# A change to a kernel

A Trainium2 kernel in Tile. Each change is traced through the code before it is run; then its result is given, and at the end why.

## The inputs

From the reference program:

~~~python
D_MODEL = 1024
BATCH = 1
SEQ = 1024
DEPTH = 1
CONV_WIDTH = 512
CONV_K = 3
N_HEADS = 8
HEAD_DIM = 64
ATTN_WIDTH = N_HEADS * HEAD_DIM
Q_BLOCK = 128
N_GROUPS = 4
EXPERTS_PER_GROUP = 8
N_EXPERTS = N_GROUPS * EXPERTS_PER_GROUP
TOP_K_IN_GROUP = 2
D_EXPERT = 256
EPS = 1e-6
IN_COLS = 3 * CONV_WIDTH + 3 * ATTN_WIDTH + N_HEADS + 2 * D_MODEL
kernel_name = "hybrid_shortconv_fox_hmoe_block"
_drawn_inputs = setup_inputs
def setup_inputs(seed: int = 0) -> dict:
    key = jax.random.key(seed)
    ks = jax.random.split(key, 22)
    f32 = jnp.float32
    L = DEPTH
    def nrm(k, shape, scale):
        return jax.random.normal(k, shape, f32) * scale
    return {
        "x": nrm(ks[0], (BATCH, SEQ, D_MODEL), 1.0),
        "c": nrm(ks[1], (BATCH, D_MODEL), 1.0),
        "w_ada": nrm(ks[2], (L, D_MODEL, 6 * D_MODEL), 0.5 * D_MODEL ** -0.5),
        "b_ada": nrm(ks[3], (L, 6 * D_MODEL), 0.02),
        "norm1_w": 1.0 + nrm(ks[4], (L, D_MODEL), 0.02),
        "w_in": nrm(ks[5], (L, D_MODEL, IN_COLS), D_MODEL ** -0.5),
        "b_forget": 4.0 + nrm(ks[6], (L, N_HEADS), 0.5),
        "conv_w": nrm(ks[7], (L, CONV_K, CONV_WIDTH), CONV_K ** -0.5),
        "q_norm_w": 1.0 + nrm(ks[8], (L, HEAD_DIM), 0.02),
        "k_norm_w": 1.0 + nrm(ks[9], (L, HEAD_DIM), 0.02),
        "w_out_conv": nrm(ks[10], (L, CONV_WIDTH, D_MODEL), CONV_WIDTH ** -0.5),
        "w_out_attn": nrm(ks[11], (L, ATTN_WIDTH, D_MODEL), ATTN_WIDTH ** -0.5),
        "w_o": nrm(ks[12], (L, D_MODEL, D_MODEL), D_MODEL ** -0.5),
        "norm2_w": 1.0 + nrm(ks[13], (L, D_MODEL), 0.02),
        "w_router_group": nrm(ks[14], (L, D_MODEL, N_GROUPS), D_MODEL ** -0.5),
        "b_router_group": nrm(ks[15], (L, N_GROUPS), 0.01),
        "w_router_expert": nrm(ks[16], (L, D_MODEL, N_EXPERTS), D_MODEL ** -0.5),
        "b_router_expert": nrm(ks[17], (L, N_EXPERTS), 0.01),
        "w_gate": nrm(ks[18], (L, N_EXPERTS, D_MODEL, D_EXPERT), D_MODEL ** -0.5),
        "w_up": nrm(ks[19], (L, N_EXPERTS, D_MODEL, D_EXPERT), D_MODEL ** -0.5),
        "w_down": nrm(ks[20], (L, N_EXPERTS, D_EXPERT, D_MODEL), D_EXPERT ** -0.5),
    }
def setup_inputs(seed=0):
    import zlib
    import numpy as np
    out = dict(_drawn_inputs(seed))
    spreads = {}
    factors = {'norm1_w': 5.763,
     'b_forget': 43.936,
     'q_norm_w': 64.0,
     'k_norm_w': 64.0,
     'norm2_w': 28.457,
     'b_router_group': 200.0,
     'b_router_expert': 64.0}
    for name, (base, spread) in spreads.items():
        noise = np.random.default_rng([zlib.crc32(name.encode()), seed]).standard_normal(out[name].shape)
        drawn = base * np.exp(spread * noise) if base else spread * noise
        out[name] = __import__('jax').numpy.asarray(drawn.astype(out[name].dtype))
    for name, factor in factors.items():
        out[name] = (out[name] * factor).astype(out[name].dtype)
    return out
~~~

## The kernel

This version passes the check below. Parts that the changes do not touch are left out, as marked.

~~~python
from contextlib import ExitStack, contextmanager
import numpy as np
import concourse.bacc as bacc
import concourse.bass as bass
import concourse.tile as tile
from concourse import mybir
from concourse.bass import ds
from concourse.bass_utils import run_bass_kernel_spmd
from concourse.masks import make_identity
F32 = mybir.dt.float32
F32R = mybir.dt.float32r
BF16 = mybir.dt.bfloat16
# ... lines 13 to 17 left out
PSUM = bass.MemoryType.PSUM
DRAM = bass.MemoryType.DRAM
P = 128
D = 1024
S = 1024
KC = D // P
TB = S // P
NH = 8
DH = 64
NE = 32
# ... lines 28 to 43 left out
def plan_room():
    fill = [t for t, n in RAW_ROOM for _ in range(n)]
    ring = [t for t in fill if t not in SPLIT_ROOM]
    free = [(0.0, t) for t, n in SPLIT_ROOM.items() if t not in fill for _ in range(n)]
    pairs, split, done = [], 0.0, 10.0
    for i in range(NCHUNK):
        if piece_of(i) in WHOLE:
            done += 4 / 3
            if i < len(fill) and fill[i] in SPLIT_ROOM:
                free.append((done, fill[i]))
            continue
        got = []
        for _ in range(2):
            got.append(min(free))
            free.remove(got[-1])
        split = max(split, got[-1][0]) + 1
        done = max(done + 1, split + 2 / 3)
        if i < len(fill) and fill[i] in SPLIT_ROOM:
            free.append((split, fill[i]))
        for _, t in got:
            free.append((done, t))
            pairs.append(t)
    return fill, ring, pairs
class Builder:
    def __init__(self, tc, a, out):
        self.tc, self.nc, self.a, self.out = tc, tc.nc, a, out
    def split(self, shape, src, lo_eng=None):
        nc = self.nc
        pool, tag, bufs = self.rawp
        raw = pool.tile(shape, F32, name=tag, tag=tag, bufs=bufs)
        nc.sync.dma_start(out=raw, in_=src)
        hi = self.wp.tile(shape, F32R, name="wphi", tag="wphi", bufs=4)
        lo = self.wp.tile(shape, F32R, name="wplo", tag="wplo", bufs=4)
        nc.scalar.activation(hi, raw, AF.Copy)
        (lo_eng or nc.vector).tensor_tensor(out=lo, in0=raw, in1=hi.bitcast(F32), op=ALU.subtract)
        return hi, lo
# ... lines 80 to 92 left out
    def build(self):
        tc, nc = self.tc, self.nc
        with ExitStack() as ctx:
            self.const = ctx.enter_context(tc.tile_pool(name="const", bufs=1))
            self.dram = ctx.enter_context(tc.tile_pool(name="scr", bufs=1, space=DRAM))
            self.setup()
            self.hp = tc.alloc_tile_pool(name="hp", bufs=4, side="left", reuse_waits="tile")
            self.hT = []
            for th in range(2):
                hi = self.hp.tile([P, KC, 512], F32R, name=f"hhi{th}", tag="H")
                lo = self.hp.tile([P, KC, 512], F32R, name=f"hlo{th}", tag="H")
                self.hT.append((hi, lo))
# ... lines 105 to 112 left out
    def setup(self):
        nc, c, a = self.nc, self.const, self.a
        self.ident = c.tile([P, P], F32, name="ident")
        make_identity(nc, self.ident)
# ... lines 117 to 130 left out
        nc.vector.tensor_copy(self.identb, self.ident)
# ... lines 132 to 151 left out
        self.d_f = d.tile([NH, S], F32, name="d_f")
# ... lines 153 to 161 left out
    def silu_c(self, pool):
# ... lines 163 to 166 left out
        nc.scalar.activation(sg, cb, AF.Sigmoid)
# ... lines 168 to 170 left out
    def load_wa(self, which, idx):
        n = self.a[which].shape[-1]
        return [self.split([P, 2, n], self.a[which][idx, k2]) for k2 in range(4)]
    def start(self):
        tc, nc, a = self.tc, self.nc, self.a
        self.wp = tc.alloc_tile_pool(name="wp", bufs=4, side="right", reuse_waits="tile")
        self.sgp = tc.alloc_tile_pool(name="sgp", bufs=1, side="right", reuse_waits="tile")
        self.stage_tile = self.sgp.tile([P, 4 * (S + 2)], F32, name="stage", tag="pa0")
        self.qvp = tc.alloc_tile_pool(name="qvp", bufs=1, side="right", reuse_waits="tile")
        self.rawp = (self.qvp, "waraw", 1)
        with tc.tile_pool(name="st", bufs=1, side="left", reuse_waits="tile") as sp, \
                tc.tile_pool(name="stps", bufs=8, space=PSUM, reuse_waits="tile") as pp:
# ... lines 183 to 190 left out
            xs, ada, ws, accs = [], {}, [], []
            def load_x(n):
                for tb in range(len(xs), len(xs) + n):
                    src = a["x"][tb * P:(tb + 1) * P, :]
                    if tb < 4:
                        xs.append(self.stage(tb, D))
                        nc.sync.dma_start(out=xs[tb], in_=src)
                    else:
                        xs.append(ld(src))
            rs = []
            def factors(pair):
# ... lines 202 to 205 left out
                rs.append(self.rstd(sp, ss, 2, 1.0 / D, f"x{pair}"))
            def norm(pair):
                r = rs[pair]
                for b in range(2):
# ... lines 210 to 212 left out
                    for q in range(2):
                        ps = pp.tile([P, 512], F32, name="stp", tag="stp")
                        for j in range(4):
                            nc.tensor.transpose(ps[:, j * P:(j + 1) * P],
                                                x[:, (4 * q + j) * P:(4 * q + j + 1) * P], self.ident)
                        dst = xnT[:, 4 * q:4 * q + 4, tb * P:(tb + 1) * P]
                        src = ps.rearrange("p (j t) -> p j t", j=4)
                        if q == 0:
                            nc.scalar.activation(dst, src, AF.Copy)
# ... lines 222 to 224 left out
            def load_w(kc):
                ada[kc] = [ld(a["w_ada"][blk]) for blk in (8 + kc, kc)]
                if kc % 2 == 0:
                    ws.append(self.split([P, 2, 392], a["w_q0"][0, kc // 2],
                                         lo_eng=nc.vector if kc < 2 else nc.gpsimd))
            def modulation(kc):
                for wt, blk in zip(ada[kc], (8 + kc, kc)):
# ... lines 232 to 234 left out
            def first(kc, th):
                hi, lo = self.hT[th]
                h = xnT[:, kc, th * 512:(th + 1) * 512]
                nc.scalar.activation(h, h, AF.Identity, scale=g1[:, kc:kc + 1], bias=self.mod[:, kc:kc + 1])
                nc.scalar.activation(hi[:, kc, :], h, AF.Copy)
                eng = nc.vector if th else nc.gpsimd
                eng.tensor_tensor(out=lo[:, kc, :], in0=h, in1=hi[:, kc, :].bitcast(F32), op=ALU.subtract)
                w = ws[kc // 2]
                for tb in range(4 * th, 4 * th + 4):
                    if kc == 0:
                        accs.append(pp.tile([P, 512], F32, name="stp", tag="stp"))
                    self.mm3(accs[tb][:, 0:392], tb, kc, w[0][:, kc % 2, :], w[1][:, kc % 2, :])
            for step in START.split():
# ... lines 248 to 251 left out
            self.z = self.qvp.tile([P, TB, NH], F32, name="z")
# ... lines 253 to 258 left out
    def mm3(self, ps, tb, kc, wh, wl):
        nc = self.nc
        hi, lo = self.hT[tb // 4]
        sl = slice((tb % 4) * P, (tb % 4 + 1) * P)
        nc.tensor.matmul(ps, hi[:, kc, sl], wh, start=(kc == 0), stop=False)
        nc.tensor.matmul(ps, hi[:, kc, sl], wl, start=False, stop=False)
        nc.tensor.matmul(ps, lo[:, kc, sl], wh, start=False, stop=(kc == KC - 1))
# ... lines 266 to 269 left out
    def qkv_evac(self, tb, ps):
        nc = self.nc
        nc.scalar.activation(self.qk[tb // 4][:, tb % 4, :], ps[:, 0:256], AF.Copy)
        vp = ps[:, 256:384].rearrange("p (h d) -> p h d", h=2)
        nc.scalar.activation(self.v[:, tb, :, 0:DH], vp, AF.Copy)
        nc.vector.tensor_tensor(out=self.v[:, tb, :, DH:P], in0=vp, in1=self.v[:, tb, :, 0:DH].bitcast(F32),
                                op=ALU.subtract)
    def forget(self):
        nc, ap = self.nc, self.atp
        n = NH * TB
        z = self.z.rearrange("p t h -> p (t h)")
        buf = ap.tile([P, S], F32, name="fgt", tag="p7")
        t = {k: buf[:, i * n:(i + 1) * n] for i, k in enumerate(("a", "e", "s", "t", "p", "lf", "tot", "f"))}
# ... lines 283 to 295 left out
        ps = self.aps.tile([P, 512], F32, name="fps", tag="T", bufs=2)
        nc.tensor.matmul(ps[:, 0:n], self.tri, t["lf"], start=True, stop=True)
        nc.tensor.matmul(ps[:, n:2 * n], self.ones, t["lf"], start=True, stop=True)
        tot = t["tot"].rearrange("p (t h) -> p t h", h=NH)
        nc.vector.memset(tot[:, 0, :], 0.0)
        for tb in range(1, TB):
            nc.vector.tensor_tensor(out=tot[:, tb, :], in0=ps[:, n + NH * tb - NH:n + NH * tb], in1=tot[:, tb - 1, :],
                                    op=ALU.add)
        nc.vector.tensor_tensor(out=t["f"], in0=ps[:, 0:n], in1=t["tot"], op=ALU.add)
        pt = self.aps.tile([P, 512], F32, name="fpt", tag="T", bufs=2)
        nc.tensor.transpose(pt[0:n, 0:P], t["f"], self.ident)
        fr = ap.tile([n, P], F32, name="fgr", tag="y")
        nc.scalar.activation(fr, pt[0:n, 0:P], AF.Copy)
        for tb in range(TB):
            nc.sync.dma_start(out=self.d_f[:, tb * P:(tb + 1) * P], in_=fr[tb * NH:(tb + 1) * NH, :])
# ... lines 311 to 314 left out
    def qk_begin(self):
        ap = self.atp
        self.q1 = [ap.tile([P, S], F32R, name="q1", tag="q1", bufs=3) for _ in range(2)]
        self.k12 = [ap.tile([P, 2, S], F32R, name="k12", tag="k12", bufs=3) for _ in range(2)]
    def qk_finish(self, th):
        nc, ap, q1, k12 = self.nc, self.atp, self.q1, self.k12
        st = self.qk[th]
        sq = self.stage(2 + th, S).rearrange("p (t c) -> p t c", t=4)
        nc.gpsimd.tensor_tensor(out=sq, in0=st, in1=st, op=ALU.mult)
        ss = ap.tile([P, 16], F32, name="ssq", tag="ssq", bufs=2)
        nc.vector.tensor_reduce(ss, sq.rearrange("p t (g d) -> p (t g) d", d=DH), axis=AX.X, op=ALU.add)
        r = self.rstd(ap, ss, 16, 1.0 / DH, "qk")
        sv = st.rearrange("p t (g d) -> p (t g) d", d=DH)
        nc.vector.tensor_tensor(out=sv, in0=sv, in1=r.unsqueeze(2).to_broadcast([P, 16, DH]), op=ALU.mult)
        cs = slice(th * 512, (th + 1) * 512)
        for which, wv in ((0, self.wq), (1, self.wk)):
            ps = self.aps.tile([P, 512], F32, name="qkT", tag="T", bufs=2)
            for t in range(4):
                nc.tensor.transpose(ps[:, t * P:(t + 1) * P], st[:, t, which * P:(which + 1) * P], self.ident)
            for j in range(2):
                own = slice(j * DH, (j + 1) * DH)
                oth = slice((1 - j) * DH, (2 - j) * DH)
                if which == 0:
                    hi, lo = q1[j][own, cs], q1[j][oth, cs]
                else:
                    hi, lo = k12[j][own, 0, cs], k12[j][own, 1, cs]
                nc.scalar.activation(hi, ps[own, :], AF.Copy, scale=wv[own, :])
                nc.vector.scalar_tensor_tensor(lo, ps[own, :], wv[own, :], hi.bitcast(F32),
                                               op0=ALU.mult, op1=ALU.subtract)
        for j in range(2):
# ... lines 345 to 350 stand in the diff
        for g in range(2):
            prob = []
            for i in range(4 * g, 4 * g + 4):
                n = (i + 1) * P
                m = ap.tile([P, 2], F32, name="m", tag="m", bufs=4)
                su = ap.tile([P, 1], F32, name="su", tag="su", bufs=4)
                pr = ap.tile([P, n], F32, name=f"p{i}", tag=f"p{i}", bufs=1)
                for b, c0 in enumerate(range(0, n, 512)):
                    w = min(512, n - c0)
                    sps = pp.tile([P, 512], F32, name="sps", tag="S", bufs=3)
                    diag = c0 + 512 >= n
                    wm = max(256, w)
                    for part in range(2):
                        nc.tensor.matmul(sps[:, 0:wm], q1[:, i * P:(i + 1) * P], k12[:, part, c0:c0 + wm],
                                         start=(part == 0), stop=(part == 1 and not diag))
                    if diag:
                        nc.tensor.matmul(sps[:, w - P:w], self.identb, self.maskb, start=False, stop=True)
                    nc.vector.tensor_tensor_reduce(out=pr[:, c0:c0 + w], in0=sps[:, 0:w], in1=fk[:, c0:c0 + w],
                                                   scale=1.0, scalar=m[:, 0:1] if b else 3.0e38, op0=ALU.add,
                                                   op1=ALU.min, accum_out=m[:, b:b + 1])
                nc.scalar.activation(pr, pr, AF.Exp, bias=m[:, b:b + 1], scale=-1.0, accum_out=su)
# ... lines 372 to 393 stand in the diff
            eng = nc.gpsimd if h == NH - 1 else nc.sync
# ... lines 395 to 400 stand in the diff
            if hp > 0:
                w = self.load_wa("w_qkv", hp - 1)
                self.qkv_begin()
                self.qk_begin()
                for tb in range(TB):
                    ps = self.aps.tile([P, 512], F32, name="qkvp", tag="A", bufs=2)
                    for kc in range(KC):
                        wh, wl = w[kc // 2]
                        self.mm3(ps[:, 0:384], tb, kc, wh[:, kc % 2, :], wl[:, kc % 2, :])
                    self.qkv_evac(tb, ps)
                    if tb % 4 == 3:
                        self.qk_finish(tb // 4)
            else:
                self.qk_begin()
                self.forget()
                for th in range(2):
                    self.qk_finish(th)
            self.conv(hp)
# ... lines 419 to 426 stand in the diff
    def projT(self, ps, th, w):
        nc = self.nc
        hi, lo = self.hT[th]
        for kc in range(KC):
            wh, wl = w(kc)
            nc.tensor.matmul(ps, wh, hi[:, kc, :], start=(kc == 0), stop=False)
            nc.tensor.matmul(ps, wh, lo[:, kc, :], start=False, stop=False)
            nc.tensor.matmul(ps, wl, hi[:, kc, :], start=False, stop=(kc == KC - 1))
    def conv(self, cc):
        nc = self.nc
        w = self.load_wa("w_conv", cc)
        u, r = self.stage(2, S + 2), self.stage(3, S)
        nc.vector.memset(u[:, 0:2], 0.0)
        for m in range(3):
            for th in range(2):
                ps = self.aps.tile([P, 512], F32, name="cps", tag="A", bufs=2)
                self.projT(ps, th, lambda kc: tuple(x[:, kc % 2, m * P:(m + 1) * P] for x in w[kc // 2]))
                us = u[:, 2 + th * 512:2 + (th + 1) * 512]
                if m == 0:
                    nc.scalar.activation(us, ps, AF.Copy)
                elif m == 1:
                    nc.vector.tensor_tensor(out=us, in0=ps, in1=us, op=ALU.mult)
                else:
                    rs = r[:, th * 512:(th + 1) * 512]
                    nc.vector.tensor_tensor(out=rs, in0=ps, in1=rs, op=ALU.mult)
                    nc.sync.dma_start(out=self.d_ya[cc * P:(cc + 1) * P, th * 512:(th + 1) * 512], in_=rs)
            if m == 1:
                nc.scalar.activation(r, u[:, 0:S], AF.Copy, scale=self.cw[:, cc, 0:1])
# ... lines 455 to 457 left out
    def load_y(self, src, th, hi, lo, pool, tag, bufs):
        nc = self.nc
        sv = src.rearrange("(k p) t -> p k t", p=P)
        for k in (0, 2):
            raw = pool.tile([P, 2, 512], F32, name="yraw", tag=tag, bufs=bufs)
            nc.sync.dma_start(out=raw, in_=sv[:, k:k + 2, th * 512:(th + 1) * 512])
            nc.scalar.activation(hi[:, k:k + 2, :], raw, AF.Copy)
            nc.vector.tensor_tensor(out=lo[:, k:k + 2, :], in0=raw, in1=hi[:, k:k + 2, :].bitcast(F32),
                                    op=ALU.subtract)
        return hi, lo
    def proj_y(self, ps, y, wt, c0):
        nc = self.nc
        for k in range(4):
            wh, wl = (x[:, k, c0:c0 + P] for x in wt)
            nc.tensor.matmul(ps, wh, y[0][:, k, :], start=(k == 0), stop=False)
            nc.tensor.matmul(ps, wh, y[1][:, k, :], start=False, stop=False)
            nc.tensor.matmul(ps, wl, y[0][:, k, :], start=False, stop=(k == 3))
    def conv_out(self):
        nc, a = self.nc, self.a
        self.pa0 = self.stage_tile[:, 0:KC * 512].rearrange("p (k t) -> p k t", k=KC)
        hi = self.qvp.tile([P, 4, 512], F32R, name="yhi", tag="v", bufs=2)
        lo = self.atp.tile([P, 4, 512], F32R, name="ylo", tag="k12", bufs=3)
        y = self.load_y(self.d_ya, 0, hi, lo, self.wp, "wplo", 4)
        for dc in range(KC):
            wt = self.split([P, 4, P], a["w_oc"][dc // 2][:, :, dc % 2 * P:(dc % 2 + 1) * P])
            ps = self.aps.tile([P, 512], F32, name="ops", tag="A", bufs=2)
            self.proj_y(ps, y, wt, 0)
# ... lines 485 to 498 stand in the diff
        mg = tc.alloc_tile_pool(name="mg", bufs=1, side="right", reuse_waits="tile")
        self.mgp = mg
        row = [mg.tile([P, D], F32, name="row", tag="row", bufs=2) for _ in range(2)]
        pa = [self.pa0, mg.tile([P, KC, 512], F32, name="pa1", tag="pa1")]
        self.rawp = (mg, "wpraw", 3)
        self.opp = tc.alloc_tile_pool(name="opp", bufs=4, space=PSUM, side="right", reuse_waits="tile")
        pp = tc.alloc_tile_pool(name="cps", bufs=2, space=PSUM, reuse_waits="tile")
        def load_y(src, th, pool, tag, bufs):
            parts = [cp.tile([P, 4, 512], F32R, name=n, tag=n, bufs=2) for n in ("yhi", "ylo")]
            return self.load_y(src, th, *parts, pool, tag, bufs)
        def conv_out(dp):
            wt = self.split([P, 4, 256], a["w_oc"][dp])
            for sub in range(2):
                ps = pp.tile([P, 512], F32, name="paps", tag="paps")
                self.proj_y(ps, ya, wt, sub * P)
                nc.scalar.activation(pa[1][:, 2 * dp + sub, :], ps, AF.Copy)
        self.cb2 = cp.tile([P, D], F32, name="cb2")
        nc.sync.dma_start(out=self.cb2, in_=self.d_c.to_broadcast([P, D]))
        self.gate1 = cp.tile([P, D], F32, name="gate1")
        wo = []
        for th in range(2):
            wt = None
            if th == 1:
                half = self.begin_wo(0)
            for dc in range(KC):
                gates = self.gates0 if (th, dc) == (0, 0) else []
                for gi in range(0 if gates else 2):
                    w = self.split([P, KC, P], a["w_g"][dc, gi])
                    ps = pp.tile([P, 512], F32, name="gps", tag="gps")
                    self.projT(ps, th, lambda kc: (w[0][:, kc, :], w[1][:, kc, :]))
                    sg = cp.tile([P, 512], F32, name="sg", tag="sg", bufs=4)
                    nc.scalar.activation(sg, ps, AF.Sigmoid)
                    gates.append(sg)
# ... lines 532 to 534 left out
                if dc % 2 == 0:
                    wt = self.split([P, 4, 256], a["w_oa"][dc // 2])
                ps = pp.tile([P, 512], F32, name="paps", tag="paps")
# ... lines 538 to 544 left out
                if th == 0 and 1 <= dc <= 4:
                    conv_out(dc - 1)
                if (th, dc) == (0, 6):
                    yb.append(load_y(self.d_yb, 1, mg, "wpraw", 3))
                n0 = 16 + 2 * (8 * th + dc)
                self.ada2(cp, pp, row, n0, n0 + 2)
                if th == 1 and dc % 2 == 1:
                    wo.append(self.load_wo(half, 0, len(wo)))
# ... lines 553 to 555 left out
        pp.release()
        self.out_proj(pa, row, wo)
        self.opp.release()
    def begin_wo(self, half):
        return [self.hp.tile([P, 4, D], F32R, name=f"wo{part}{half}", tag="H") for part in ("hi", "lo")]
    def load_wo(self, parts, half, k):
        nc = self.nc
        hi, lo = (t[:, k, :] for t in parts)
        pool, tag, bufs = (self.mgp, "wpraw", 3) if k < 3 else (self.wp, "wphi", 4)
# ... lines 565 to 567 left out
        nc.scalar.activation(hi, raw, AF.Copy)
        nc.vector.tensor_tensor(out=lo, in0=raw, in1=hi.bitcast(F32), op=ALU.subtract)
        return hi, lo
    def ada2(self, cp, pp, row, n0, n1):
        nc, a = self.nc, self.a
        for blk in range(n0, n1):
# ... lines 574 to 582 left out
            pt = pp.tile([KC, P], F32, name="rowps", tag="paps")
            nc.tensor.transpose(pt, m, self.ident)
# ... lines 585 to 590 left out
    def out_proj(self, pa, row, wo):
        tc, nc, a = self.tc, self.nc, self.a
        shift2, g2 = row
        with ExitStack() as ctx:
            dp = ctx.enter_context(tc.tile_pool(name="dp", bufs=2, side="right", reuse_waits="tile"))
            pp = ctx.enter_context(tc.tile_pool(name="dps", bufs=2, space=PSUM, reuse_waits="tile"))
            self.out_init = []
            def prepare(tb):
# ... lines 599 to 601 left out
                nc.scalar.activation(mh, src, AF.Copy)
                nc.vector.tensor_tensor(out=ml, in0=src, in1=mh.bitcast(F32), op=ALU.subtract)
# ... lines 604 to 606 left out
            def product(o, lhs, which, kc, cs, start=False, stop=False):
                return nc.tensor.matmul(o[cs.start][:, 0:cs.stop - cs.start], lhs[:, kc, :], wo[kc][which][:, cs],
                                        start=start, stop=stop)
            def low(mh, ml, o, cols=halves):
                for cs in cols:
                    o[cs.start] = self.opp.tile([P, 512], F32, name="ops")
                for kc in range(KC):
                    for cs in cols:
                        done = product(o, mh, 1, kc, cs, start=(kc == 0))
                return done
            def high(mh, ml, o, cols=halves, parts=(0, 1)):
                for lhs in [(mh, ml)[i] for i in parts]:
                    for kc in range(KC):
                        for cs in cols:
                            done = product(o, lhs, 0, kc, cs, stop=(lhs is ml and kc == KC - 1))
# ... lines 622 to 626 left out
            def transposed(x, cs, b, xTh, xTl):
                ps = pp.tile([P, 512], F32, name="xT")
                ks = range(cs.start // P, cs.stop // P)
                for j, kc in enumerate(ks):
                    turned = nc.tensor.transpose(ps[:, j * P:(j + 1) * P], x[:, kc * P:(kc + 1) * P], self.ident)
                pv = ps[:, 0:len(ks) * P].rearrange("p (j t) -> p j t", j=len(ks))
                dh, dl = (t[:, ks[0]:ks[-1] + 1, b * P:(b + 1) * P] for t in (xTh, xTl))
                copied = nc.scalar.activation(dh, pv, AF.Copy)
                low = nc.vector.tensor_tensor(out=dl, in0=pv, in1=dh.bitcast(F32), op=ALU.subtract)
                return copied, turned, low
            def logits(rps, cs, b, xTh, xTl):
                for kc in range(cs.start // P, cs.stop // P):
                    for w, t in enumerate((xTh, xTl)):
# ... lines 640 to 643 left out
            def last_pair(before):
                xTh = dp.tile([P, KC, 256], F32R, name="xTh", bufs=1)
                xTl = dp.tile([P, KC, 256], F32R, name="xTl", bufs=1)
                rps = pp.tile([P, 512], F32, name="rps", tag="rps")
                rs, xs, ms, sums = [], [], [], []
                def begin(b):
                    x = dp.tile([P, D], F32, name="xr")
                    self.x_last = nc.sync.dma_start(out=x, in_=a["x"][(6 + b) * P:(7 + b) * P, :])
                    xs.append(x)
                    ms.append(prepare(6 + b))
                    sums.append(dp.tile([P, 3], F32, name="ss3"))
# ... lines 655 to 657 left out
                def turned(b, cs):
                    with self.in_order() as order:
                        copied, last, low = transposed(xs[b], cs, b, xTh, xTl)
                        order(last)
                    return copied, low
                def routed(b, cs):
                    with self.in_order() as order:
                        order(logits(rps, cs, b, xTh, xTl))
                def scale(b, n):
                    x, ss = xs[b], sums[b]
                    self.out_init.append(nc.scalar.dma_start(out=self.out[(6 + b) * P:(7 + b) * P, :], in_=x))
                    for i in range(1, n):
                        nc.vector.tensor_tensor(out=ss[:, 0:1], in0=ss[:, 0:1], in1=ss[:, i:i + 1], op=ALU.add)
                    rs.append(self.rstd(dp, ss[:, 0:1], 1, 1.0 / D, f"d{b}"))
# ... lines 672 to 676 left out
                with self.in_order() as order:
                    order(low(*ms[1], ends[:2]))
                for q, cs in enumerate(halves):
                    added(0, q, cs)
                    behind, _ = turned(0, cs)
                    with self.in_order() as order:
                        order(high(*ms[1], ends[:1], (q,)))
                scale(0, 2)
                added(1, 0, ends[0])
                with self.in_order() as order:
                    order(high(*ms[1], ends[1:2]))
                with self.in_order() as order, tc.issue_after(behind.ins):
                    order(next(before))
# ... lines 690 to 692 left out
                _, split = turned(1, ends[0])
                added(1, 1, ends[1])
                with tc.issue_after(split.ins):
# ... lines 696 to 702 left out
                own = self.route(dp, pp, 3, None, None, rs, rps)
                next(own)
                with self.in_order() as order:
                    low(*ms[1], ends[2:])
                    order(high(*ms[1], ends[2:]))
                turned(1, ends[1])
                added(1, 2, ends[2])
                copied, split = turned(1, ends[2])
                scale(1, 3)
                with tc.issue_after(split.ins):
# ... lines 713 to 715 left out
                with self.in_order() as order, tc.issue_after(behind.ins):
                    order(next(before))
                    done = next(before)
                    self.route_weights(self.choice_weights(*done[0:1], *done[2:7])[0], *done)
                dead = self.opp.tile([P, 512], F32, name="ops")
                with self.in_order() as order:
                    order(self.warm(dead, 22))
                choice = next(own)
                zeroed = self.zero_rows(copied)
                with tc.issue_after(zeroed.ins):
                    val, last = self.choice_weights(*choice)
                with tc.issue_after(stored.ins):
                    self.raw_fill("H0")
                with tc.issue_after(self.chosen.ins):
                    nc.vector.scalar_tensor_tensor(u, u, rs[1], shift2, op0=ALU.mult, op1=ALU.add)
                stored = nc.sync.dma_start(out=self.d_h2[7 * P:8 * P, :], in_=u)
                with self.in_order() as order, tc.issue_after(last.ins):
                    order(next(own))
                with self.in_order() as order:
                    order(self.warm(dead, 5))
                self.raw_rest(stored)
                with self.in_order() as order, tc.issue_after(last.ins), tc.issue_after(zeroed.ins):
                    order(next(own))
                with self.in_order() as order:
                    order(self.warm(dead, 10))
                return val, done, next(own)
            for pair in range(3):
                rs, rps = [], None
                if pair == 2:
                    rps = pp.tile([P, 512], F32, name="rps", tag="rps")
                if pair == 0:
                    self.route_consts(dp)
                for b in range(2):
# ... lines 749 to 757 left out
                    self.out_init.append(nc.scalar.dma_start(out=self.out[tb * P:(tb + 1) * P, :], in_=x))
                    if tb == 0:
                        self.route_setup(dp, pp)
# ... lines 761 to 763 left out
                    for cs in halves:
                        copied = transposed(x, cs, b, xTh, xTl)[0]
                        if rps is not None:
                            logits(rps, cs, b, xTh, xTl)
                    ss = dp.tile([P, 2], F32, name="ss2")
                    with tc.issue_after(copied.ins):
                        for q, cs in enumerate(halves):
# ... lines 771 to 773 left out
                    rs.append(r)
# ... lines 775 to 779 left out
                steps = self.route(dp, pp, pair, xTh, xTl, rs, rps)
# ... lines 781 to 785 left out
            self.gather_rows(0, CAP, self.tabi[:, self.order[0]:self.order[0] + 1])
            with tc.issue_after(self.table_last.ins):
# ... lines 788 to 817 left out
    def route_setup(self, dp, pp):
# ... lines 819 to 823 left out
        for kc in range(1, KC):
            nc.vector.scalar_tensor_tensor(cc, wr[:, kc, :], self.mod[:, 24 + kc:25 + kc], cc,
                                           op0=ALU.mult, op1=ALU.add)
        ps = pp.tile([P, 512], F32, name="rps0", tag="rps")
# ... lines 828 to 833 left out
        nc.scalar.activation(self.wrc[:, :, 0:36], wr, AF.Copy)
        nc.vector.tensor_tensor(out=self.wrc[:, :, 36:72], in0=wr, in1=self.wrc[:, :, 0:36].bitcast(F32),
                                op=ALU.subtract)
    def after(self, ins, others, reason):
        for o in others:
            self.tc.add_manual_dep(ins.ins, o.ins.name, mybir.DependencyInfo(mybir.DependencyClass.Sync,
                                                                            mybir.DependencyReason.DATA), reason=reason)
    @contextmanager
    def in_order(self):
        def order(ins):
            self.pe_last = ins
        with self.tc.issue_after(self.pe_last.ins):
            yield order
    def warm(self, ps, n):
        w = self.wrc.rearrange("p k c -> p (k c)")
        for _ in range(n):
            last = self.nc.tensor.matmul(ps[:, 0:512], w[:, 0:P], w[:, 0:512], start=True, stop=True)
        return last
    def unordered(self, ins, others, befores, reason):
        for o in others:
            self.tc.declare_no_dep(ins.ins, o.ins, reason=reason)
        self.after(ins, befores, reason)
        return ins
    def route(self, dp, pp, g, xTh, xTl, rs, ps=None):
        nc = self.nc
        nb, nt, tbs = 2, 2 * P, (2 * g, 2 * g + 1)
        def T(shape, name, dt=F32):
            t = name if name == "twts" else f"{name}{g // 3}"
            return dp.tile(shape, dt, name=t, tag=t, bufs=1)
        L = T([P, 2, 36], "L")
        if ps is None:
            ps = pp.tile([P, 512], F32, name="rps", tag="rps")
            for kc in range(KC):
                for w, x in enumerate((xTh, xTl)):
# ... lines 868 to 870 left out
            nc.scalar.activation(lt, ps[0:72, 0:nt], AF.Copy)
            for b in range(nb):
                nc.tensor.transpose(ps[:, 256 + b * 72:328 + b * 72], lt[:, b * P:(b + 1) * P], self.ident[0:72, 0:72])
        ps2 = ps[:, 256:400]
        for b in range(nb):
            if g == 3 and b == 1:
                yield None
# ... lines 878 to 881 left out
        def first_max(v, n, rev, nm):
            m = T([P, 2], f"{nm}m")
            nc.vector.tensor_reduce(m, v, axis=AX.X, op=ALU.max)
            e = T([P, 2, n], f"{nm}e")
            nc.vector.tensor_tensor(out=e, in0=v, in1=m.unsqueeze(2).to_broadcast([P, nb, n]), op=ALU.is_equal)
            nc.vector.tensor_tensor(out=e, in0=e, in1=rev.unsqueeze(1).to_broadcast([P, nb, n]), op=ALU.mult)
            r = T([P, 2], f"{nm}r")
# ... lines 889 to 891 left out
        gm, og, _ = first_max(lg, 4, self.rev[:, NE - 4:NE], "fg")
        nc.vector.tensor_scalar(og, og, -1.0, 1e30, op0=ALU.add, op1=ALU.mult)
        lm = T([P, 2, NE], "lm")
# ... lines 895 to 901 left out
        oh = T([P, 2, NE], "oh", BF16)
        self.chosen = nc.vector.tensor_tensor(out=oh, in0=o1, in1=o2, op=ALU.add)
        if g == 3:
            yield g, T, lg, gm, m1, m2
# ... lines 906 to 915 left out
        yield ranked
# ... lines 917 to 919 left out
        ids = T([P, 2, 2, 2, NE], "tids", BF16)
        for k, o in enumerate((o1, o2)):
            for b in range(nb):
                for i in range(2):
                    self.tids_last = nc.scalar.activation(ids[:, k, b, i, :], o[:, b, :], AF.Copy, scale=self.val[:, tbs[b], i:i + 1])
        rk = T([P, 2, 2], "rk")
        ro = T([P, 2, 2, NE], "ro")
        lhs = T([P, 2, 2, P], "tlhs", BF16)
        for k, o in enumerate((o1, o2)):
# ... lines 929 to 939 left out
        acc = self.tacc
        self.tabi_last = nc.vector.tensor_tensor(out=self.tabi if g == 3 else acc[:, 0, :], in0=acc[:, 0, :], in1=pt,
                                                 op=ALU.subtract)
        if g == 3:
            with self.tc.issue_after(self.tabi_last.ins):
                count()
        yield self.table_last
        yield g, ps, T, lg, gm, m1, m2, o1, o2, r1, r2, rk, lhs
    def choice_weights(self, g, T, lg, gm, m1, m2):
        nc, nb = self.nc, 2
        ex = T([P, 2, 4], "ex")
        nc.gpsimd.tensor_tensor(out=ex, in0=lg, in1=gm.unsqueeze(2).to_broadcast([P, nb, 4]), op=ALU.subtract)
        nc.scalar.activation(ex, ex, AF.Exp)
        psel = T([P, 2], "psel")
        nc.vector.tensor_reduce(psel, ex, axis=AX.X, op=ALU.add)
        nc.vector.reciprocal(psel, psel)
        _, rec = self.recq[g]
        wt = rec.bitcast(F32)
        e2 = T([P, 2], "e2")
        nc.gpsimd.tensor_tensor(out=e2, in0=m2, in1=m1, op=ALU.subtract)
        self.exp_last = nc.scalar.activation(e2, e2, AF.Exp)
        den = T([P, 2], "den")
        nc.gpsimd.tensor_scalar(den, e2, 1.0, None, op0=ALU.add)
        last = nc.vector.reciprocal(den, den)
# ... lines 964 to 968 left out
        val = T([P, 2, 2, 3], "tval", BF16)
        tm = T([P, 2, 2], "tm")
        w = wt[:, :, :, 1]
        nc.gpsimd.tensor_copy(val[:, :, :, 0], w)
        nc.gpsimd.tensor_tensor(out=tm, in0=w, in1=val[:, :, :, 0], op=ALU.subtract)
        nc.gpsimd.tensor_copy(val[:, :, :, 1], tm)
        nc.gpsimd.tensor_tensor(out=val[:, :, :, 2], in0=tm, in1=val[:, :, :, 1], op=ALU.subtract)
        return val, last
    def route_weights(self, val, g, ps, T, lg, gm, m1, m2, o1, o2, r1, r2, rk, lhs):
        nc, nb, acc = self.nc, 2, self.tacc
        kb = [(k, b) for k in range(2) for b in range(nb)]
        pw = ps[:, 0:32]
        wts = T([P, 2, 2, 3, NE], "twts", BF16)
        for k, b in kb:
            o = (o1, o2)[k]
            with ExitStack() as behind:
                if g == 3:
                    behind.enter_context(self.tc.issue_after(self.gather.ins))
# ... lines 987 to 993 left out
        nc.vector.tensor_tensor(out=self.tabw if g == 3 else acc[:, 1, :], in0=acc[:, 1, :], in1=pw, op=ALU.add)
    def route_index(self, g, ps, T, lg, gm, m1, m2, o1, o2, r1, r2, rk, lhs):
        nc = self.nc
        idx, _ = self.recq[g]
        with self.tc.issue_after(self.tabi_last.ins):
            ee = T([P, 2, 2], "ee")
            for k, r in enumerate((r1, r2)):
                nc.vector.tensor_scalar(ee[:, k, :], r, -1.0, float(NE + (P - 1) * NCOL), op0=ALU.mult, op1=ALU.add)
            ri, ei, ra = (T([P, 2, 2], n, I32) for n in ("ri", "ei", "ra"))
# ... lines 1003 to 1011 left out
    def scatter(self, g, k):
# ... lines 1013 to 1015 left out
        for b in range(2):
            ins = nc.gpsimd.indirect_dma_start(
                out=tab, out_offset=bass.IndirectOffsetOnAxis(ap=idx[:, k, b:b + 1].bitcast(U32), axis=0),
                in_=rec[:, k, b, :], in_offset=None)
            self.recs.append(self.unordered(ins, self.recs, self.tab_init, "no two records share a row"))
    def route_finish(self, dp, pp):
        nc = self.nc
        ps = pp.tile([P, 256], F32, name="cntp", tag="aT")
        nc.tensor.matmul(ps[:, 0:NE], self.onesb, self.csum, start=True, stop=True)
        def T(shape, name, dt=F32):
            return dp.tile(shape, dt, name=name, tag=name, bufs=1)
        ci, nf, inc = T([P, NE], "ci", I32), T([P, NE], "nf"), T([P, NE], "inc")
# ... lines 1028 to 1031 left out
        zero = T([P, NE], "zero")
        nc.vector.memset(zero, 0.0)
        nc.vector.tensor_tensor_scan(inc, nf, zero, 0.0, op0=ALU.add, op1=ALU.add)
        j = T([P, 1], "jidx")
        nc.gpsimd.iota(j, pattern=[[0, 1]], base=0, channel_multiplier=1, allow_small_or_imprecise_dtypes=True)
        cmp = T([P, NE], "cmp")
        nc.vector.tensor_scalar(cmp, inc, j, None, op0=ALU.is_le)
        code = T([P, 2], "code")
        nc.vector.tensor_reduce(code[:, 0:1], cmp, axis=AX.X, op=ALU.add)
        nc.vector.tensor_tensor(out=cmp, in0=cmp, in1=inc, op=ALU.mult)
        bs = T([P, 1], "bs")
        nc.vector.tensor_reduce(bs, cmp, axis=AX.X, op=ALU.max)
        nc.vector.tensor_tensor(out=bs, in0=j, in1=bs, op=ALU.subtract)
# ... lines 1045 to 1051 left out
    def raw_begin(self):
        a = self.a
        self.order = [8 * g + e for e in range(8) for g in range(4)]
        gu = [[a["w_gu"][e, q] for q in range(2)] for e in self.order] + [[]]
        wd = [[]] + [[a["w_d"][e]] for e in self.order]
        self.twos = [p for g, w in zip(gu, wd) for p in g + w]
# ... lines 1058 to 1063 left out
    def raw_rest(self, stored):
        with self.tc.issue_after(stored.ins):
            self.raw_fill("H1")
            self.raw_fill("H2", "H3", "wpraw")
    def zero_rows(self, late):
# ... lines 1069 to 1071 left out
        with self.tc.issue_after(late.ins):
            for t in self.xg:
                zeroed = self.nc.scalar.activation(t.rearrange("p (a b) -> p a b", a=KC), self.ones.unsqueeze(1)
                                                   .to_broadcast([P, KC, P]), AF.Copy, scale=0.0)
        return zeroed
    def raw_next(self, limit):
# ... lines 1078 to 1088 left out
        else:
            self.raws.append(self.raw_load(self.half(src, i % 2)))
# ... lines 1091 to 1120 left out
    def moe(self):
        tc, nc, a = self.tc, self.nc, self.a
        with ExitStack() as ctx:
            mp = ctx.enter_context(tc.tile_pool(name="mp", bufs=2, side="left", reuse_waits="tile"))
            pp = ctx.enter_context(tc.tile_pool(name="mps", bufs=2, space=PSUM, reuse_waits="tile"))
            self.mp, self.pp = mp, pp
            self.wk = tc.alloc_tile_pool(name="wk", bufs=2, side="left", reuse_waits="tile")
# ... lines 1128 to 1133 left out
            with tc.issue_after(ld.ins):
# ... lines 1135 to 1137 left out
            xs = self.tokens(0, CAP, self.tabi[:, self.order[0]:self.order[0] + 1])
            jobs, acts = [], None
            for n, e in enumerate(self.order):
                if n in SCATTERS:
                    with tc.issue_after(self.gather.ins):
                        for g, k in SCATTERS[n]:
                            self.scatter(g, k)
                if n == 14:
                    self.route_finish(mp, pp)
# ... lines 1147 to 1153 left out
                def between():
                    if n < NE - 1:
                        f = self.order[n + 1]
                        following.append(self.tokens(n + 1, CAP, self.tabi[:, f:f + 1]))
# ... lines 1158 to 1160 left out
                jobs.append([xs[0]])
# ... lines 1162 to 1164 left out
            self.wk = ctx.enter_context(tc.tile_pool(name="wko", bufs=1, side="left", reuse_waits="tile"))
# ... lines 1166 to 1180 left out
    def whole(self, src):
        return self.raws.pop(0) if src is None else self.raw_load(src)
    def piece_done(self, src):
        i = self.npiece
        self.npiece += 1
        if src is None and self.slot_of(i) in self.ring:
# ... lines 1187 to 1189 left out
    def piece(self, src):
# ... lines 1191 to 1194 left out
        hi, lo = (self.piece_tile(t, list(raw.shape), F32R) for t in self.pairs[2 * i:2 * i + 2] or ("mhi", "row"))
        with ExitStack() as late:
            if i < 6:
                late.enter_context(self.tc.issue_after(self.tabi_last.ins))
                late.enter_context(self.tc.issue_after(self.tids_last.ins))
            nc.scalar.activation(hi, raw, AF.Copy)
            nc.vector.tensor_tensor(out=lo, in0=raw, in1=hi.bitcast(F32), op=ALU.subtract)
        self.piece_done(src)
        return hi, lo
# ... lines 1204 to 1212 left out
    def tokens(self, n, m, idx):
        nc, wk, pp = self.nc, self.wk, self.pp
# ... lines 1215 to 1219 left out
        ps = pp.tile([P, KC, P], F32, name="xT", tag="xT", bufs=1)
        with self.in_turn(n) as turn:
            for kc in range(KC):
                turn(nc.tensor.transpose(ps[:, kc, 0:m], x[0:m, kc * P:(kc + 1) * P], self.ident[0:m, 0:m]))
        nc.scalar.activation(xf, ps[:, 0:nw, 0:m], AF.Copy)
        nc.scalar.activation(xh, ps[:, nw:KC, 0:m], AF.Copy)
        nc.vector.tensor_tensor(out=xl, in0=ps[:, nw:KC, 0:m], in1=xh.bitcast(F32), op=ALU.subtract)
        return idx, nw, xf, xh, xl
    @contextmanager
    def in_turn(self, n):
        def turn(ins):
            self.turn = ins if n < NE else None
        with ExitStack() as ctx:
            if n < NE and self.turn is not None:
                ctx.enter_context(self.tc.issue_after(self.turn.ins))
            yield turn
    def front(self, n, m, nw, xf, xh, xl, comb, wgu_src, before=None, between=None):
        nc, wk, pp = self.nc, self.wk, self.pp
        gu = pp.tile([P, 512], F32, name="gu", tag="gu")[0:m, :]
        for q in range(4):
# ... lines 1240 to 1250 left out
            with self.in_turn(n) as turn:
                for kc in ks:
                    wh, wl = (t[:, kc % 2, :] for t in w)
                    nc.tensor.matmul(gu, xh[:, kc - nw, :], wh, start=(kc == 0), stop=False)
                    nc.tensor.matmul(gu, xh[:, kc - nw, :], wl, start=False, stop=False)
                    turn(nc.tensor.matmul(gu, xl[:, kc - nw, :], wh, start=False, stop=(kc == KC - 1)))
# ... lines 1257 to 1262 left out
    def turned(self, n, m, s):
        nc, wk, pp = self.nc, self.wk, self.pp
        ps = pp.tile([P, 256], F32, name="aT", tag="aT")
        with self.in_turn(n) as turn:
            for j in range(2):
                turn(nc.tensor.transpose(ps[:, j * P:j * P + m], s[:, j * P:(j + 1) * P], self.ident[0:m, 0:m]))
# ... lines 1269 to 1271 left out
        nc.scalar.activation(ah, pv, AF.Copy)
        nc.vector.tensor_tensor(out=al, in0=pv, in1=ah.bitcast(F32), op=ALU.subtract)
        return ah, al
    def back(self, n, m, idx, ah, al, wd_src):
        nc, wk, pp = self.nc, self.wk, self.pp
        wd = [self.piece(wd_src[q]) for q in range(2)]
        y = wk.tile([P, D], F32, name="y", bufs=2 if n < NE else 1)[0:m, :]
        yp = pp.tile([P, D], F32, name="yp", tag="yp", bufs=1)[0:m, :]
        with self.in_turn(n) as turn:
            for nn in range(2):
                cs = slice(nn * 512, (nn + 1) * 512)
                for j in range(2):
                    wh, wl = wd[j]
                    nc.tensor.matmul(yp[:, cs], ah[:, j, :], wh[:, cs], start=(j == 0), stop=False)
                    nc.tensor.matmul(yp[:, cs], ah[:, j, :], wl[:, cs], start=False, stop=False)
                    turn(nc.tensor.matmul(yp[:, cs], al[:, j, :], wh[:, cs], start=False, stop=(j == 1)))
        nc.vector.tensor_tensor(out=y, in0=yp, in1=self.gate2[0:m, :], op=ALU.mult)
        ins = nc.gpsimd.indirect_dma_start(out=self.out, out_offset=bass.IndirectOffsetOnAxis(ap=idx, axis=0),
# ... lines 1290 to 1348 left out
~~~

## The check

Each version is built for the chip and then run in the instruction-level simulator with its race detector on. The run must end, and the outputs must be finite and agree with the reference within bounds. A version can fail by a data race, a semaphore race, a deadlock, NaN or inf, wrong values, a read of memory that it has not written, or a refusal by the build. The simulator fills memory that was never written with NaN and refuses most reads of bytes that still belong to an earlier tile. Tile gives a tile its slot at its first write; tiles of one tag take their slots in the order in which the code first writes them, while other ready work may be reordered; a deadlock over slots is found when the kernel is built.

## Change 1, to the kernel above

~~~diff
--- before.py
+++ after.py
@@ -345,6 +345,20 @@
             own = slice(j * DH, (j + 1) * DH)
             oth = slice((1 - j) * DH, (2 - j) * DH)
             nc.sync.dma_start(out=k12[j][oth, :, cs].bitcast(F32), in_=k12[j][own, :, cs].bitcast(F32))
+    @contextmanager
+    def beside(self, others, n=0):
+        work = [w for _, w in zip(range(n), others)]
+        if self.filling is None:
+            yield lambda ins: None
+            return
+        def order(ins):
+            self.filling = ins
+        with ExitStack() as ctx:
+            if self.filling:
+                ctx.enter_context(self.tc.issue_after(self.filling.ins))
+            for w in work:
+                order(w())
+            yield order
     def head(self, h, q1, k12, v, fk):
         nc, ap, pp = self.nc, self.atp, self.aps
         j2 = h % 2
@@ -372,22 +386,35 @@
                 nc.vector.reciprocal(su, su)
                 nc.gpsimd.tensor_scalar(pr, pr, su, 1.0, op0=ALU.mult, op1=ALU.mult)
                 prob.append(pr)
+            others = iter(())
+            if (h, g) == (NH - 1, 1):
+                self.conv_out()
+                others = self.first_gates()
             acc = pp.tile([P, 512], F32, name="pv", tag="PV", bufs=1)
             last = 4 * g + 3
-            for j in range(last + 1):
-                i0 = max(4 * g, j)
-                off = (i0 - 4 * g) * P
-                tp = pp.tile([P, 512], F32, name="pT", tag="T", bufs=2)
-                for i in range(i0, last + 1):
-                    o = (i - 4 * g) * P
-                    nc.tensor.transpose(tp[:, o:o + P], prob[i - 4 * g][:, j * P:(j + 1) * P], self.ident)
-                ph = ap.tile([P, 512], F32R, name="ph", tag="ph", bufs=2)
-                pl = ap.tile([P, 512], F32R, name="pl", tag="pl", bufs=2)
-                nc.scalar.activation(ph[:, off:], tp[:, off:], AF.Copy)
-                nc.vector.tensor_tensor(out=pl[:, off:], in0=tp[:, off:], in1=ph[:, off:].bitcast(F32),
-                                        op=ALU.subtract)
-                nc.tensor.matmul(acc[:, off:], v[:, j, j2, :], ph[:, off:], start=(j == 0), stop=False)
-                nc.tensor.matmul(acc[:, off:], v[:, j, j2, :], pl[:, off:], start=False, stop=(j == last))
+            parts = []
+            for j in range(last + 2):
+                if j <= last:
+                    i0 = max(4 * g, j)
+                    off = (i0 - 4 * g) * P
+                    tp = pp.tile([P, 512], F32, name="pT", tag="T", bufs=2)
+                    with self.beside(others) as order:
+                        for i in range(i0, last + 1):
+                            o = (i - 4 * g) * P
+                            order(nc.tensor.transpose(tp[:, o:o + P], prob[i - 4 * g][:, j * P:(j + 1) * P],
+                                                      self.ident))
+                    ph = ap.tile([P, 512], F32R, name="ph", tag="ph", bufs=2)
+                    pl = ap.tile([P, 512], F32R, name="pl", tag="pl", bufs=2)
+                    nc.scalar.activation(ph[:, off:], tp[:, off:], AF.Copy)
+                    nc.vector.tensor_tensor(out=pl[:, off:], in0=tp[:, off:], in1=ph[:, off:].bitcast(F32),
+                                            op=ALU.subtract)
+                    parts.append((off, ph, pl))
+                if j > 0:
+                    with self.beside(others, 6) as order:
+                        off, *ps = parts[j - 1]
+                        for n, p in enumerate(ps):
+                            order(nc.tensor.matmul(acc[:, off:], v[:, j - 1, j2, :], p[:, off:],
+                                                   start=(j == 1 and n == 0), stop=(j == last + 1 and n == 1)))
             y = ap.tile([DH, 512], F32, name="y", tag="y", bufs=1)
             nc.scalar.activation(y, acc[DH:P, :], AF.Copy)
             nc.vector.tensor_tensor(out=y, in0=acc[0:DH, :], in1=y, op=ALU.add)
@@ -395,6 +422,7 @@
             eng.dma_start(out=self.d_yb[h * DH:(h + 1) * DH, g * 512:(g + 1) * 512], in_=y)
     def attention(self):
         tc = self.tc
+        self.filling = None
         self.atp = tc.alloc_tile_pool(name="attn", bufs=1, side="left", reuse_waits="tile")
         self.aps = tc.alloc_tile_pool(name="aps", bufs=1, space=PSUM, reuse_waits="tile")
         for hp in range(4):
@@ -419,8 +447,6 @@
             q1, k12, v = self.q1, self.k12, self.v
             for j in range(2):
                 self.head(2 * hp + j, q1[j], k12[j], v, self.keyrow(2 * hp + j))
-        self.conv_out()
-        self.first_gates()
         self.atp.release()
         self.qvp.release()
         self.aps.release()
@@ -485,14 +511,26 @@
             nc.scalar.activation(self.pa0[:, dc, :], ps, AF.Copy)
     def first_gates(self):
         nc = self.nc
+        self.filling = False
         both = self.wp.tile([P, 2, 512], F32, name="sg0", tag="wplo", bufs=4)
         self.rawp = (self.wp, "wplo", 4)
-        for gi in range(2):
-            w = self.split([P, KC, P], self.a["w_g"][0, gi])
-            ps = self.aps.tile([P, 512], F32, name="ops", tag="A", bufs=2)
-            self.projT(ps, 0, lambda kc: (w[0][:, kc, :], w[1][:, kc, :]))
-            nc.scalar.activation(both[:, gi, :], ps, AF.Sigmoid)
         self.gates0 = [both[:, gi, :] for gi in range(2)]
+        ws = [self.split([P, KC, P], self.a["w_g"][0, gi]) for gi in range(2)]
+        hi, lo = self.hT[0]
+        def product(ps, gi, kc, n):
+            wh, wl = ws[gi][0][:, kc, :], ws[gi][1][:, kc, :]
+            ins = nc.tensor.matmul(ps, wl if n == 2 else wh, lo[:, kc, :] if n == 1 else hi[:, kc, :],
+                                   start=(kc == 0 and n == 0), stop=(kc == KC - 1 and n == 2))
+            if kc == KC - 1 and n == 2:
+                nc.scalar.activation(self.gates0[gi], ps, AF.Sigmoid)
+            return ins
+        def products():
+            for gi in range(2):
+                ps = self.aps.tile([P, 512], F32, name="ops", tag="A", bufs=2)
+                for kc in range(KC):
+                    for n in range(3):
+                        yield lambda: product(ps, gi, kc, n)
+        return products()
     def mid(self):
         tc, nc, a = self.tc, self.nc, self.a
         cp = tc.alloc_tile_pool(name="cp", bufs=1, side="left", reuse_waits="tile")
~~~

### Trace

1. Hunks in order.
 - `beside` is added. It pulls up to `n` callables from `others`, chains PE instructions through `self.filling`, and calls them.
 - `head`: for (h, g) = (7, 1), `conv_out` and `first_gates` are called before the PV loop. The PV loop is skewed by one: transposes of j, then products of j-1. Tags T, PV, ph and pl are touched.
 - `attention`: `self.filling = None` is added, and the two calls at the end are removed.
 - `first_gates`: both weight splits come first (tags wphi, wplo), `both` is in wplo, PSUM tag A, and a generator of 48 callables is returned.

2. Skewed PV loop, g=0, last=3, so j runs 0..4.
 - j=0: i0=0, off=0, ph0 and pl0 are written, no product.
 - j=1: off=128, ph1 and pl1 are written; then `off, *ps = parts[0]` gives off=0, with start at `j == 1 and n == 0`.
 - j=2: ph2 needs the slot of ph0 (bufs=2). Its reader was emitted in trip 1, before this write.
 - j=4: no transposes; `parts[3]`, off=384, stop on n=1.
 - For g=1, j runs 0..8, off is 0 up to j=4, and the last product uses `parts[7]`.
 - The start matmul covers all 512 columns, and `v[:, j - 1, ...]` matches the part. Overwriting `off` is harmless, since the next trip recomputes it. This closes.

3. `beside` for the other heads: `self.filling` is None, so it yields a lambda that ignores its argument and returns. `others` is `iter(())`, so `work` is empty. The name is set at the top of `attention`, before any `head`. This closes.

4. Does the earlier `conv_out` disturb operands that are still live?
 - `yhi` takes tag "v" with bufs=2. The current `v` is the hp=3 tile, so the free slot is the one of hp=2, whose reads are all emitted.
 - `ylo` takes "k12" with bufs=3. Every score matmul of h=7 is emitted before the call.
 - `pa0` overwrites the stage tile. `keyrow`'s body is left out, but `fk` is read only by `tensor_tensor_reduce`, already emitted for g=1. `prob` lies in tags p4..p7.
 - Tile orders the new writes behind those reads, so nothing read by the remaining PV loop is lost.

5. wplo slots (4) in `first_gates`.
 - First writes now come in the order raw0, lo0, raw1, lo1, both, because `both` is first written by the Sigmoid.
 - raw0's readers are the Copy and the subtract inside the first `split`, so its slot is free for the fifth tile. lo0, raw1, lo1 and both fit at once.
 - wphi needs two of its four slots. Nothing here waits on a later instruction, so no slot cycle is formed.

6. PE ordering.
 - `first_gates` sets `self.filling = False`, so the first `beside` adds no edge; later ones hang behind the last recorded PE instruction.
 - The gate products wait for weight splits and for tag A slots, freed by the `conv_out` evacuations. Neither depends on PV. The transposes wait for `prob` and for T slots, freed by copies of emitted transposes. No cycle.

7. The count of callables: 2 gates × 8 kc × 3 = 48. Calls with n=6 happen for j=1..8, so 8 × 6 = 48. `zip(range(n), others)` asks the range first, so nothing is pulled and lost at the end of a batch. The transposes call `beside(others)` with n=0 and pull nothing. The count closes.

8. What does each callable compute? The generator runs `yield lambda: product(ps, gi, kc, n)`. These four names are locals of `products`, captured by cell and not by value. `beside` first builds `work = [w for _, w in zip(range(n), others)]` completely, and only later runs `for w in work: order(w())`. When are the names looked up? At `w()`, after all six pulls.

9. First batch (j=1): the pulls advance the generator through (kc,n) = (0,0), (0,1), (0,2), (1,0), (1,1), (1,2) and leave it suspended at (1,2). All six lambdas then call `product(ps, 0, 1, 2)`. That is six copies of `wl` × `hi` at kc=1, with `start=(kc == 0 and n == 0)` False each time. The products for kc=0, and both `wh` products of kc=1, are never issued.

10. Middle and last batches.
 - Batch 2 issues (3,2) six times, batch 3 issues (5,2) and batch 4 issues (7,2).
 - In batch 4 each call has `kc == KC - 1 and n == 2`, so six stopping matmuls and six Sigmoids are emitted.
 - Batches 5 to 8 repeat this for gi=1, where `ps` is the second tile. At the last batch both gates have been written, so no unwritten gate is read later.
 - Gate 0 therefore holds the Sigmoid of six times the low-part products of kc=1, 3, 5 and 7, plus whatever was in the bank. The full hi×hi term is absent.

11. What was in the bank? Tag A has two slots, last used by `conv_out`'s `ops` tiles, whose matmuls wrote all 128 partitions × 512 columns. The Trainium skill's PSUM page says that a matmul without the first flag adds where the bit is set, and that a matmul with that flag clears the bits. So the new tile accumulates onto the old conv projection, which is finite. Is this addition refused as a read of another tile's bytes? The matmul names `ps` only as its output; its named inputs `wl` and `hi` are valid. The printed lines do not show whether the implicit read of an accumulation is held against tile ownership. If it is, a refusal comes first.

12. Do the wrong gates reach the output? `gates = self.gates0 if (th, dc) == (0, 0)` uses them for 512 tokens and 128 channels of the merged result, which then goes through `out_proj`, the residual and the routing. A Sigmoid of a stale conv projection is unrelated to the real gate, so the error is far above rounding. Sigmoid stays in 0..1, so no NaN arises here.

13. Weighing. The skewed loop, the slots, the ordering and the count hold. The late-bound lambda fails on every schedule: 48 planned products become eight distinct ones, each issued six times, and neither group has a start. The forecast is finite wrong values; the second possibility is a refusal of the startless accumulation over the earlier tile's PSUM bytes.

Verdict before the run: it gives wrong values (chance of passing: 3 in 100).

### Result

The version read memory that it had not written, or went out of bounds.

~~~text
RuntimeError: Attempt to read data for psum tensor ops_4510 (id: 301) accessed memory that's potentially conflicting with
  - ops_4444 (line 509, 
~~~

## Trying a fix

Steps 8 to 11 found this. The message names psum tensor `ops_4510`, a gate tile that no `start` matmul opened, in conflict with `ops_4444`, the earlier tag A tile from line 509; its further entries are cut off. Each callable has to carry its own `ps`, `gi`, `kc` and `n`, so they must be bound at the yield.

~~~diff
--- before.py
+++ after.py
@@ -530,5 +530,5 @@
                 for kc in range(KC):
                     for n in range(3):
-                        yield lambda: product(ps, gi, kc, n)
+                        yield lambda ps=ps, gi=gi, kc=kc, n=n: product(ps, gi, kc, n)
         return products()
     def mid(self):
~~~

Default arguments are evaluated when each lambda is made, so the 48 callables become 48 distinct products. Each gate gets one `start` at `kc == 0 and n == 0`, one `stop`, and one Sigmoid, and `w()` still takes no argument. The eight batches of six consume all of them. What remains is a fault the refusal hid: a slot cycle in wplo or tag A, or a shifted order in the rest of the kernel. The trace found none. Chance of passing: 88 in 100.

The patched version passed the check.

The pass confirms that binding at the yield cures the fault: the callables become 48 distinct products and each gate tile gets its start. The patch gives up nothing and adds no order. A slot cycle in change 1 would have been found when it was built, before the run, so the refusal could not have hidden one there. Calling each callable inside `beside` as soon as it is pulled would also give each product its own values (not run). The skew, the earlier `conv_out` and the chaining passed only together, so none is proven alone, and the patched version was not run on a chip.

## Why change 1 failed

A Python closure looks its names up when called, and a matmul without start reads its destination where the bit is set. Under the check's stated rule, that read is refused while the bytes belong to an earlier tile. Before the change, `first_gates` issued each matmul at once through `projT`, whose `start=(kc == 0)` opened every tile.

A chip would compute wrong gates. The Trainium skill's PSUM page says a matmul without the first flag adds where the bit is set, and `conv_out`'s matmuls set those bits. The gates would be a Sigmoid of a stale projection plus repeated low terms, with no error raised (not run).

The trace in hindsight. Steps 8 to 10 reached the cause, and their counts hold.

The false forecast is in step 13. Step 11 left open whether "the implicit read of an accumulation is held against tile ownership", arguing that "The matmul names `ps` only as its output". Step 13 then ranked finite wrong values above the refusal.

The rule quoted in step 11, adding where the bit is set, already makes the destination an input, and the check refuses most reads of bytes that still belong to an earlier tile. With `start=(kc == 0 and n == 0)` false on the first product into a fresh `name="ops", tag="A", bufs=2` tile, that read comes before any Sigmoid or output. The refusal therefore followed from facts already on the page. Step 12's wrong values are a later effect of the same fault, and the pass of the patched version showed no second fault behind it.

To carry over. When matmuls are deferred as closures made in a loop and pulled in batches, check which values each holds when called, and whether the first product into each new PSUM tile still has its start flag. If it has none and nothing has written the new tile before it, count that matmul as a read of the slot's earlier tile where the bit is set.
